# A change to a kernel

A Trainium2 kernel in raw Bass. Each change is traced through the code before it is run; then its result is given, and at the end why.

## The inputs

From the reference program:

~~~python
D_MODEL = 1024
BATCH = 1
SEQ = 1024
DEPTH = 1
GLA_HEADS = 4
GLA_DK = 64
GLA_DV = 128
GLA_QK_DIM = GLA_HEADS * GLA_DK
GLA_V_DIM = GLA_HEADS * GLA_DV
GATE_RANK = 16
GATE_NORMALIZER = 16.0
CHUNK = 64
CONV_DIM = 512
CONV_WIDTH = 3
IN_SPLITS = (GLA_QK_DIM, GLA_QK_DIM, GLA_V_DIM, GLA_V_DIM, GATE_RANK, CONV_DIM, CONV_DIM, CONV_DIM)
IN_DIM = sum(IN_SPLITS)
MIX_DIM = GLA_V_DIM + CONV_DIM
FFN_HIDDEN = int(math.ceil(8 * D_MODEL / 3 / 256) * 256)
PLE_DIM = 256
NORM_EPS = 1e-6
D_MIX = D_MODEL
HEAD_DIM = 64
W_A = D_MIX // 4
W_B = D_MIX // 4
W_C = D_MIX - W_A - W_B
N_HEADS_A = W_A // HEAD_DIM
N_Q_HEADS = W_C // HEAD_DIM
GQA_GROUP = 4
N_KV_HEADS = N_Q_HEADS // GQA_GROUP
KV_W = N_KV_HEADS * HEAD_DIM
CHUNK_2 = 128
CONV_WIDTH_2 = 31
CONV_PAD = CONV_WIDTH_2 // 2
WINDOW = 128
BLOCK = 128
N_BUCKETS = 32
MAX_DISTANCE = 128
LN_EPS = 1e-5
NEG_INF = -1e30
DEEPNORM_ALPHA = (2 * DEPTH) ** 0.25
DEEPNORM_BETA = (8 * DEPTH) ** -0.25
def setup_inputs(seed=0):
    out = dict(first_inputs(seed))
    for name, value in second_inputs(seed + 1).items():
        if name != "x":
            out[name + "_2"] = value
    return out
def setup_inputs(seed=0):
    import zlib
    import numpy as np
    out = dict(_drawn_inputs(seed))
    spreads = {}
    factors = {'b_gate': 3.565,
     'gn_g': 3.135,
     'ln3_g': 8.0,
     'ln_in_b_2': 2.77,
     'gmlp_ln_g_2': 8.0,
     'gmlp_ln_b_2': 51.005,
     'b_spatial_2': 6.169,
     'conv_b_2': 8.0,
     'conv_ln_g_2': 8.0,
     'conv_ln_b_2': 39.028,
     'attn_sink_2': 64.0,
     'rel_bias_2': 5.439,
     'post_ln_b_2': 2.737}
    for name, (base, spread) in spreads.items():
        noise = np.random.default_rng([zlib.crc32(name.encode()), seed]).standard_normal(out[name].shape)
        drawn = base * np.exp(spread * noise) if base else spread * noise
        out[name] = __import__('jax').numpy.asarray(drawn.astype(out[name].dtype))
    for name, factor in factors.items():
        out[name] = (out[name] * factor).astype(out[name].dtype)
    return out
~~~

## The kernel

This version passes the check below. Parts that the changes do not touch are left out, as marked.

~~~python
import math
from contextlib import ExitStack
import concourse.bass as bass
from concourse import mybir
import numpy as np
F32 = mybir.dt.float32
F32R = mybir.dt.float32r
I32 = mybir.dt.int32
ALU = mybir.AluOpType
ACT = mybir.ActivationFunctionType
AX_X = mybir.AxisListType.X
P = 128
T = 1024
HT = 512
D = 1024
KT = D // P
SLOT = KT * P
GLA_H, DK, DV = 4, 64, 128
QK_TILES = GLA_H * DK // P
NCH = T // P
LEVELS = 7
GROUPS1 = 3
RANK = 16
# ... lines 24 to 32 left out
BAND = 3 * P
# ... lines 34 to 62 left out
PARTS = KT - 1
class Tick:
    def __init__(self, eng, sem):
        self.eng, self.sem, self.base, self.k, self.i, self.per = eng, sem, 0, 0, None, 0
    def enter(self, i, per, start=0):
        self.base, self.k, self.i, self.per, self.start = self.base + self.k - start * per, 0, i, per, start
# ... lines 69 to 78 left out
    def wait(self, value=None):
        self.eng.wait_ge(self.sem, self.now() if value is None else value)
def build(nc, x_t, p_t, weights, vec, w_gate_up, consts, masks, onehot, window, rel_bias, w_sp, rows, b_sp, bias_scratch,
          out):
    with ExitStack() as ctx:
        def sem(name):
            return ctx.enter_context(nc.semaphore(name))
# ... lines 86 to 88 left out
        def at(name, kb, shape, dt=F32):
# ... lines 90 to 95 left out
        R = at("R", 184, [P, T])
        sq = at("sq", 188, [P, 2, T])
        acc = at("acc", 196, [P, T])
        C0 = 200
        ident = at("ident", C0, [P, P])
        ones = at("ones", C0 + 0.5, [P, P])
# ... lines 102 to 116 left out
        E = at("E", 104, [P, LEVELS + 2, QK_TILES, P])
# ... lines 118 to 124 left out
        on = at("on", 198, [P, GLA_H, DV])
# ... lines 126 to 134 left out
        acc2 = at("acc2", 120, [P, T])
        mean = at("mean", 124, [P, T])
# ... lines 137 to 141 left out
        acc3, mean2 = at("acc3", 32, [P, T]), at("mean2", 36, [P, T])
# ... lines 143 to 152 left out
        bias = [at("bias0", 8, [P, 4, BAND]), at("bias1", 24, [P, 4, BAND])]
# ... lines 154 to 170 left out
        G = [ctx.enter_context(nc.psum_tensor(f"G{i}", [P, T], F32)) for i in range(2)]
        U = ctx.enter_context(nc.psum_tensor("U", [P, 4, HT], F32))
        U01 = U[:, 0:2, :].rearrange("p a n -> p (a n)")
        U23 = U[:, 2:4, :].rearrange("p a n -> p (a n)")
        S_bank = [U[:, 0, :], U[:, 1, :], G[1][:, 0:HT], G[1][:, HT:T]]
        vec_in, const_in, const2_in, bias_in, x_back, p_in, stored, fvec_out = map(
            sem, ("vec_in", "const_in", "const2_in", "bias_in", "x_back", "p_in", "stored", "fvec_out"))
        x_in = [sem(f"x_in{k}") for k in range(KT)]
        w_in = [sem(f"w_in{u}") for u in range(2)]
        w_hi_done, w_split, w_used = map(sem, ("w_hi_done", "w_split", "w_used"))
        acc_done = sem("acc_done")
        acc_free = [sem(f"acc_free{u}") for u in range(2)]
        op_hi, op_lo = sem("op_hi"), sem("op_lo")
        sq_done, sum_done = sem("sq_done"), sem("sum_done")
        stat_done, root_done, norm_done = map(sem, ("stat_done", "root_done", "norm_done"))
        act_tick, dve_tick = sem("act_tick"), sem("dve_tick")
        f_done, fv_done, ones_done, low_done = map(sem, ("f_done", "fv_done", "ones_done", "low_done"))
        logit_done, sp_done, la_done, cum_done, vtr_done, V_done, sg_done = map(
            sem, ("logit_done", "sp_done", "la_done", "cum_done", "vtr_done", "V_done", "sg_done"))
        D_done, E_done, K_done, kdt_done, kdT_done, lvl_done, lvl_used = map(
            sem, ("D_done", "E_done", "K_done", "kdt_done", "kdT_done", "lvl_done", "lvl_used"))
        o_done, kv_done, st_done, rt_done, on_done, ot_done, out_free, cu_done, tap_done = map(
# ... lines 193 to 198 stand in the diff
            sem, ("yb_done", "avt_done", "avtok_done", "bag_done", "vrt_done", "vn_done", "mixa_done", "ua_done",
                  "cvt_done", "Vt_done"))
        csum_done, cstat, cmean, cd_done, csq, crt, cn_done, csilu, cs_done = map(
            sem, ("csum_done", "cstat", "cmean", "cd_done", "csq", "crt", "cn_done", "csilu", "cs_done"))
        k0_done, k_hi_done, q_hi_done = map(sem, ("k0_done", "k_hi_done", "q_hi_done"))
        k_lo_done = [sem(f"k_lo_done{g}") for g in range(2)]
        qs_done, s_done, sb_done, nm_done, p_done, es_done, pt_done, pT_done, pv_done, oN_done, oT_done, yc_done = map(
            sem, ("qs_done", "s_done", "sb_done", "nm_done", "p_done", "es_done", "pt_done", "pT_done", "pv_done",
                  "oN_done", "oT_done", "yc_done"))
# ... lines 208 to 213 stand in the diff
            return range(3 * grp, min(3 * grp + 3, LEVELS + 1))
        def col(name, j=0):
            return vecs[:, bass.ds(VEC[name] + j, 1)]
        def f(ap):
            return ap.bitcast(F32)
# ... lines 219 to 221 left out
        def _(sp):
# ... lines 223 to 230 left out
            small = [(ones, consts[:, P:2 * P]), (oneh, onehot), (relb, rel_bias), (win, window), (ident, consts[:, 0:P]),
                     (tri, consts[:, 2 * P:3 * P]), (wgu, w_gate_up)]
            for dst, src in small:
                sp.dma_start(dst[:, :], src).then_inc(const_in, 16)
# ... lines 235 to 247 left out
        def keys_lo(eng, g):
            own, other = rows_of(g)
            eng.wait_ge(k_hi_done, 2 * g + 2)
            eng.tensor_tensor(k_lo[g][own, :], ck[own, :], f(k_hi[g][own, :]), ALU.subtract).then_inc(k_lo_done[g], 1)
            eng.wait_ge(k_lo_done[g], 1)
            eng.tensor_tensor(k_lo[g][other, :], ck[own, :], f(k_hi[g][own, :]), ALU.subtract).then_inc(k_lo_done[g], 1)
        @block.gpsimd
        def _(pool):
            def split(u, s, dst, wait=True):
                pool.wait_ge(w_in[u], s * 8 + (16 if u == 0 else 8))
                if wait:
# ... lines 259 to 261 left out
                pool.tensor_scalar(hi, raw[:, u, :], 1.0, None, ALU.mult).then_inc(w_hi_done, 1)
                pool.wait_ge(w_hi_done, s + 1)
                pool.tensor_tensor(lo, raw[:, u, :], f(hi), ALU.subtract).then_inc(w_split, 1)
            bufs = [(w_hi[:, u, :], w_lo[:, u, :]) for u in range(2)]
            split(0, 0, bufs[0], wait=False)
            split(1, 1, bufs[1], wait=False)
# ... lines 268 to 270 left out
            def subtract_mean(n, m):
                pool.wait_ge(mean_done, n)
                for k in range(KT // 2, KT):
                    pool.tensor_tensor(h[:, k, :], h[:, k, :], m[:, :], ALU.subtract).then_inc(cen_done, 1)
            subtract_mean(2, mean)
            split(0, S_IN2 + 1, bufs[0])
            split(1, S_IN2 + 2, (w3_hi[:, :], w3_lo[:, :]), wait=False)
# ... lines 278 to 304 left out
        def _(pe):
            def three(u, c, n, g, hi, lo, k, start, stop, first=False, last=None):
                wh, wl = (w[:, c * P:(c + 1) * P] for w in ((w_hi[:, u, :], w_lo[:, u, :]) if u < 2 else (w3_hi, w3_lo)))
                for w, x, s0, s1 in ((wh, hi, start, False), (wh, lo, False, False), (wl, hi, False, stop)):
                    for b in range(2):
                        mm = pe.matmul(G[g][:, b * HT:(b + 1) * HT], w, x[:, k, b * HT:(b + 1) * HT], start=s0, stop=s1)
                        if first:
                            mm.then_inc(w_used, 1)
                            first = False
                if last is not None:
                    mm.then_inc(last, 1)
            def gemm(u, s, a, g, hi, lo, op=None, free=True, before=None):
# ... lines 317 to 319 left out
                for k in range(KT):
# ... lines 321 to 324 left out
                    three(u, k, KT, g, hi, lo, k, k == 0, k == KT - 1,
                          first=(k == 0 and not (isinstance(s, int) and s == 0)),
# ... lines 327 to 335 left out
            def sums(dst, src, what=stat_done, start=True, stop=True, used=False):
                for b in range(2):
                    mm = pe.matmul(dst[:, b * HT:(b + 1) * HT], ones[:, :], src[:, b * HT:(b + 1) * HT],
                                   start=start, stop=stop)
                    if used and b == 0:
                        mm.then_inc(w_used, 1)
                if stop:
                    mm.then_inc(what, 1)
# ... lines 344 to 354 left out
            for c in range(NCH):
                mm = pe.matmul(U[:, c // 2, c % 2 * 256:c % 2 * 256 + 256], glT[0:RANK + 1, c * P:(c + 1) * P], wgu[:, :],
                               start=True, stop=True)
            mm.then_inc(logit_done, 1)
            def turn_v(j):
                pe.wait_ge(acc_free[1], j + S_VG // 2 + 1)
                for c in range(NCH):
                    mm = pe.transpose(U01[:, c * P:(c + 1) * P], vT[:, c * P:(c + 1) * P], ident[:, :])
# ... lines 363 to 365 left out
            for j in range(QK_TILES):
                for c in range(NCH):
                    mm = pe.matmul(U[:, 2 * j + c // 4, c % 4 * P:(c % 4 + 1) * P], la[:, c, j * P:(j + 1) * P], tri[:, :],
# ... lines 369 to 381 left out
            with pe.Fori(0, 2) as i:
# ... lines 383 to 392 left out
                def scores(m, grp):
# ... lines 394 to 397 left out
                    if grp == GROUPS1 - 1:
                        pe.wait_ge(st_done, c + 1)
                        for j in range(QK_TILES):
                            mm = pe.transpose(U[:, 3, j * P:(j + 1) * P], E[:, LEVELS, j, :], ident[:, :])
                        mm.then_inc(kdt_done, 1)
                    pe.wait_ge(lvl_used, GROUPS1 * c + grp + 1)
                    for l in levels(grp):
                        at_col = l % 3 * P
                        if l < LEVELS:
                            for j in range(QK_TILES):
                                mm = pe.matmul(U[:, j, at_col:at_col + P], E[:, l, j, :], qt[:, l, j, :, :].rearrange("p r n -> p (r n)"),
                                          start=True, stop=True)
                            continue
                        for hd in range(GLA_H):
                            r, j = slice(64 * (hd % 2), 64 * (hd % 2) + 64), hd // 2
                            mm = pe.matmul(U[:, hd % 2, at_col + j * P:at_col + (j + 1) * P], kc[r, j, :], qc[r, j, :], start=True, stop=True)
                    mm.then_inc(lvl_done, 1)
                def outputs(m):
# ... lines 416 to 419 left out
                    for j in range(QK_TILES):
                        pe.matmul(U[:, 2, j * 2 * DV:(j + 1) * 2 * DV], qh[:, m % 2, j, :], state[:, j, :],
                                  start=True, stop=False)
                        for r in range(2):
                            hd = 2 * j + r
                            vv = V[:, bass.ds(c, 1), hd * DV:(hd + 1) * DV].rearrange("p a n -> p (a n)")
                            mm = pe.matmul(U[:, 2, hd * DV:(hd + 1) * DV], Ssb[:, m % 2, r, j, :], vv, start=False, stop=(r == 1))
                    mm.then_inc(o_done, 1)
                    for j in range(QK_TILES):
                        vv = V[:, bass.ds(c, 1), j * 2 * DV:(j + 1) * 2 * DV].rearrange("p a n -> p (a n)")
                        mm = pe.matmul(U[:, 3, j * 2 * DV:(j + 1) * 2 * DV], kdT[:, j, :], vv, start=True, stop=True)
                    mm.then_inc(kv_done, 1)
                def turn_o(m):
                    pe.wait_ge(on_done, 4 * i + m + 1)
                    for hd in range(GLA_H):
                        mm = pe.transpose(U[:, 2, hd * P:(hd + 1) * P], on[:, hd, :], ident[:, :])
                    mm.then_inc(ot_done, 1)
# ... lines 437 to 446 left out
            for n, k in enumerate(order):
                pe.wait_ge(op_lo, KT + n + 1)
                three(1, k, KT, 1, B_hi, B_lo, k, n == 0, n == KT - 1, first=(n == 0),
# ... lines 450 to 454 left out
            def up(s, a, first=False):
                for n in range(4):
                    u = (n + 1) % 2
                    gemm(u, s + n, a + (n + 1) // 2, u, A_hi, A_lo, op=2 * KT if first and n == 0 else None)
                    if first and n == 0:
                        pe.wait_ge(sum_done, 2 * KT)
                        sums(U01, acc)
# ... lines 462 to 465 left out
            up(S_FFN, C_FFN // 2, first=True)
# ... lines 467 to 475 left out
            pe.wait_ge(sum_done, 3 * KT)
            sums(U01, acc)
            gemm4(0, S_PROJ + 1, C_PROJ // 2 + 2, 1, p_hi, p_lo, 0)
            gemm(1, S_PLE, C_PLE // 2, 1, A_hi, A_lo, op=3 * KT)
            gemm(0, S_PLE + 1, C_PLE // 2 + 1, 0, A_hi, A_lo)
# ... lines 481 to 499 stand in the diff
            a2 = C_IN2 // 2
            for k in range(KT):
                for u in (1, 0):
                    if k == 0:
                        pe.wait_ge(w_split, S_IN2 + 2 - u)
                        pe.wait_ge(acc_free[u], a2 + 1 - u)
                    pe.wait_ge(op_lo, 4 * KT + k + 1)
                    three(u, k, KT, u, B_hi, B_lo, k, k == 0, k == KT - 1, first=(k == KT - 1 and u == 0),
# ... lines 508 to 516 left out
            for j in range(2):
                for c in range(NBLK):
                    mm = pe.transpose((U01, U23)[j][:, c * P:(c + 1) * P], avT[:, j, c * P:(c + 1) * P], ident[:, :])
            mm.then_inc(avt_done, 1)
# ... lines 521 to 523 left out
            sums(U01, t1, cstat)
# ... lines 525 to 527 left out
            sums(U23, t1, cstat)
# ... lines 529 to 531 left out
            for c in range(NBLK):
                mm = pe.transpose(U01[:, c * P:(c + 1) * P], cvT[:, c * P:(c + 1) * P], ident[:, :])
            mm.then_inc(cvt_done, 1)
# ... lines 535 to 538 left out
            for j in range(2):
                if j == 0:
                    dst = U23
                else:
                    dst = U01
                    pe.wait_ge(Vt_done, 1)
                for c in range(NBLK):
                    for r in range(2):
                        hd = 2 * j + r
                        mm = pe.matmul(dst[64 * r:64 * r + 64, c * P:(c + 1) * P], vn[:, c, hd * HD:(hd + 1) * HD],
                                       wsp[:, hd, :], start=True, stop=True)
                mm.then_inc(mixa_done, 1)
# ... lines 551 to 564 left out
            def turn_weights(n, par, hd, nkb):
# ... lines 566 to 569 left out
                for kb in range(nkb):
                    mm = pe.transpose(G[0][:, hd % 2 * HT + kb * P:hd % 2 * HT + (kb + 1) * P],
                                      sS[:, par, hd, kb * P:(kb + 1) * P], ident[:, :])
                mm.then_inc(pt_done, 1)
            def values(n, par, hd, nkb, kb0):
# ... lines 575 to 578 left out
                for kb in range(nkb):
                    vv = Vt[:, bass.ds(kb0 + kb, 1), (hd // 4) * HD:(hd // 4) * HD + HD].rearrange("p a n -> p (a n)")
                    mm = pe.matmul(U[:, 2 + par, c0:c0 + HD], pT[:, hd % 2, kb, :], vv, start=(kb == 0), stop=(kb == nkb - 1))
                mm.then_inc(pv_done, 1)
            def turn_att(n, par):
                pe.wait_ge(oN_done, n + 1)
                for j in range(4):
                    mm = pe.transpose(U[:, 2 + par, j * P:(j + 1) * P], oN[:, j * P:(j + 1) * P], ident[:, :])
                mm.then_inc(oT_done, 1)
# ... lines 588 to 608 left out
                weigh(2 * i + 1, 1, 3, 2 * i, BAND), weigh(2 * i + 2, 0, 3, 2 * i + 1, BAND)
            weigh(5, 1, 3, 4, 2 * P), weigh(6, 0, 3, 5), weigh(7, 1, 2, 6), turn_att(7, 1)
            gemm(1, S_OUT2, C_OUT2 // 2, 1, B_hi, B_lo, op=5 * KT)
            gemm(0, S_OUT2 + 1, C_OUT2 // 2 + 1, 0, B_hi, B_lo)
            gemm(1, S_OUT2 + 2, C_OUT2 // 2 + 1, 1, B_hi, B_lo, before=lambda: shift_sum(PARTS + 1, acc3))
            gemm(0, S_OUT2 + 3, C_OUT2 // 2 + 2, 0, B_hi, B_lo)
# ... lines 615 to 621 stand in the diff
            def squares(src, u, last_wait, scale=1.0):
                act.wait_ge(sum_done, last_wait)
                act.nop(nofuse=True)
                act.activation(sq[:, u, :], src, ACT.Square, scale=scale).then_inc(sq_done, 1)
            act.wait_ge(vec_in, 16)
            for k in range(KT):
                act.wait_ge(x_in[k], 16)
                act.activation(A_hi[:, k, :], h[:, k, :], ACT.Copy, scale=col("ln1", k)).then_inc(op_hi, 1)
# ... lines 630 to 634 left out
            def root(n, src, scale, eps, dst=R, at_stat=None):
                act.wait_ge(stat_done, at_stat)
                act.activation(dst[:, :], src, ACT.Sqrt, bias=col(eps), scale=scale).then_inc(root_done, 1)
            root(1, U01, 1.0 / D, "eps", at_stat=1)
# ... lines 639 to 641 left out
            act.dma_start(bias_scratch, fvec[:, :].unsqueeze(1).broadcast_to([HEADS2, P, 512])).then_inc(fvec_out, 16)
            act.wait_ge(fvec_out, 16)
            logits = U[:, :, :].rearrange("p a n -> p (a n)")
# ... lines 645 to 647 left out
            tick.wait()
            tick(act.activation(sp_flat, sp_flat, ACT.Exp, scale=-1.0))
            tick.wait()
            act.activation(sp_flat, sp_flat, ACT.Ln, bias=col("one")).then_inc(sp_done, 1)
# ... lines 652 to 655 left out
            def values(j):
                act.wait_ge(vtr_done, j + 1)
                act.nop(nofuse=True)
                act.activation(V[:, :, bass.ds(j * DV, DV)], U01.rearrange("p (c n) -> p c n", c=NCH), ACT.Copy).then_inc(V_done, 1)
# ... lines 660 to 666 left out
            with act.Fori(0, 2) as i:
                tick.enter(i, 4 * 5)
                def decays(m):
# ... lines 670 to 672 left out
                    for dst, src in ((kc, kT), (qc, qT)):
                        act.activation(dst[:, :, :], src[:, :, bass.ds(c * P, P)], ACT.Copy)
# ... lines 675 to 678 left out
                def turned(m):
                    act.wait_ge(kdt_done, 4 * i + m + 1)
                    act.activation(kdT[:, :, :].rearrange("p j n -> p (j n)"), U[:, 3, 0:QK_TILES * P], ACT.Copy).then_inc(kdT_done, 1)
                def rms(m):
                    act.wait_ge(o_done, 4 * i + m + 1)
                    for hd in range(GLA_H):
                        tick.wait()
                        tick(act.activation(osq[:, :], U[:, 2, hd * DV:(hd + 1) * DV], ACT.Square, accum_out=ms[:, hd:hd + 1]))
                    tick.wait()
                    act.activation(rs[:, :], ms[:, :], ACT.Sqrt, bias=col("eps"), scale=1.0 / DV).then_inc(rt_done, 1)
                def first_tap(jj):
                    act.wait_ge(cu_done, 2 * i + jj + 1)
                    act.nop(nofuse=True)
                    act.activation(tile(y, 2 * i + jj), cu[:, :], ACT.Copy, scale=col("conv", 2 * i + jj + 2 * 4)).then_inc(tap_done, 1)
# ... lines 693 to 699 left out
            for k in (4, 5, 6, 7, 0, 1, 2, 3):
# ... lines 701 to 704 left out
                src = y[:, k - 4, :] if k >= 4 else sgo[:, k, :]
                act.activation(B_hi[:, k, :], src, ACT.Copy).then_inc(op_hi, 1)
# ... lines 707 to 711 left out
            with act.Fori(0, 4) as i:
                for u in range(2):
                    act.wait_ge(acc_free[1 - u], i + (C_OUT + u) // 2 + 1)
                    act.nop(nofuse=True)
                    act.activation(tile(A_hi, 2 * i + u), tile(h, 2 * i + u), ACT.Copy, scale=col("ln2", 2 * i + u)).then_inc(op_hi, 1)
                    squares(tile(h, 2 * i + u), u, 2 * i + KT + u - 1)
            root(2, U01, 1.0 / D, "eps", at_stat=2)
# ... lines 719 to 733 left out
            with act.Fori(0, 4) as i:
                for u in range(2):
                    act.wait_ge(acc_free[1 - u], i + (C_PROJ - 8 + u) // 2 + 1)
                    act.nop(nofuse=True)
                    act.activation(tile(A_hi, 2 * i + u), tile(h, 2 * i + u), ACT.Copy, scale=col("ln3", 2 * i + u)).then_inc(op_hi, 1)
# ... lines 739 to 746 left out
            root(3, U01, 1.0 / D, "eps", at_stat=3)
# ... lines 748 to 752 left out
            def token_mean(n, dst, features):
                act.wait_ge(stat_done, n)
                act.activation(dst[:, :], U01, ACT.Copy, scale=1.0 / features).then_inc(mean_done, 1)
# ... lines 756 to 760 left out
            token_mean(4, mean, 2 * P)
# ... lines 762 to 764 left out
            with act.Fori(1, 4) as i:
                for u in range(2):
                    k, e = 2 * i + u, 4 * i + 2 * u + E3
                    sigmoid(k, i, u)
                    squares(tile(h, k), 0, e - 1, rms)
                    act.wait_ge(d_done, k + 1)
# ... lines 771 to 777 stand in the diff
                act.activation(tile(h, k), tile(h, k), ACT.Identity, bias=col("lnin_b", k), scale=col("lnin_g", k)).then_inc(x2_done, 1)
                act.wait_ge(x2_done, k + 1)
                act.nop(nofuse=True)
                act.activation(tile(B_hi, k), tile(h, k), ACT.Copy).then_inc(op_hi, 1)
            def read(n, dst, func, scale=1.0):
                g = (n + 1) % 2
# ... lines 784 to 801 left out
            for j in range(2):
                act.activation(vn[:, :, j * P:(j + 1) * P], (U01, U23)[j].rearrange("p (c n) -> p c n", c=NBLK), ACT.Copy).then_inc(avtok_done, 1)
# ... lines 804 to 806 left out
            act.activation(vrs[:, :], bag[:, :, 1:2].rearrange("p c n -> p (c n)"), ACT.Sqrt, bias=col("ln_eps")).then_inc(vrt_done, 1)
            act.wait_ge(cstat, 1)
            act.activation(t1[:, :], U01, ACT.Copy, scale=1.0 / CH2).then_inc(cmean, 1)
# ... lines 810 to 817 left out
            act.activation(t2[:, :], U23, ACT.Sqrt, bias=col("ln_eps"), scale=1.0 / CH2).then_inc(crt, 1)
            read(18, cg[:, 0, :], ACT.Silu)
            read(19, cg[:, 1, :], ACT.Silu)
            for j in range(2):
                act.wait_ge(cn_done, j + 1)
                act.activation(co[:, j, :], co[:, j, :], ACT.Silu, bias=col("cln_b", j), scale=col("cln_g", j)).then_inc(csilu, 1)
            act.wait_ge(cvt_done, 1)
            act.activation(Vt[:, :, :].rearrange("p c n -> p (c n)"), U01, ACT.Copy).then_inc(Vt_done, 1)
# ... lines 826 to 829 left out
            for g in range(2):
                act.dma_start(bias[g][:, :, :], bias_view[:, 4 * g:4 * g + 4, :]).then_inc(bias_in, 16)
# ... lines 832 to 837 left out
            def exps(n, par, hd, width):
# ... lines 839 to 841 left out
                act.activation(s, s, ACT.Exp, bias=nm[:, par, hd:hd + 1], accum_out=den[:, par, hd:hd + 1]).then_inc(p_done, 1)
# ... lines 843 to 863 left out
            for k in range(KT):
                src = ua[:, k, :] if k < 2 else co[:, k - 2, :] if k < 4 else cg[:, k - 4, :]
                act.activation(B_hi[:, k, :], src, ACT.Copy).then_inc(op_hi, 1)
            token_mean(7, mean2, 2 * P)
            for k in range(2):
                act.wait_ge(d_done, KT + k + 1)
                squares(h[:, k, :], k, 5 * KT + k - 1)
            with act.Fori(1, 4) as i:
                for u in range(2):
                    act.wait_ge(d_done, 2 * i + KT + u + 1)
# ... lines 874 to 880 stand in the diff
                act.activation(tile(h, k), tile(h, k), ACT.Identity, bias=col("post_b", k), scale=col("post_g", k)).then_inc(fin_done, 1)
        @block.vector
        def _(dve):
            tick = Tick(dve, dve_tick)
            def read_out(a, g, dst):
                dve.wait_ge(acc_done, a + 1)
                dve.tensor_tensor(dst, G[g][:, :], R[:, :], ALU.mult).then_inc(acc_free[g], 1)
            def inverse(n, dst=R):
                dve.wait_ge(root_done, n)
                dve.reciprocal(dst[:, :], dst[:, :]).then_inc(norm_done, 1)
            def clear(t):
                tick(dve.memset(t, 0.0))
                tick.wait()
            def add_square(u, e, e_sq):
                dve.wait_ge(sq_done, e_sq + 1)
                dve.wait_ge(sum_done, e)
                dve.tensor_tensor(acc[:, :], acc[:, :], sq[:, u, :], ALU.add).then_inc(sum_done, 1)
            def low(dst_hi, dst_lo, k_hi, k_lo, src, n, gain=None, done=None):
                dve.wait_ge(op_hi, n + 1)
                if gain is None:
                    ins = dve.tensor_tensor(tile(dst_lo, k_lo), src, f(tile(dst_hi, k_hi)), ALU.subtract)
                else:
                    ins = dve.scalar_tensor_tensor(tile(dst_lo, k_lo), src, gain, f(tile(dst_hi, k_hi)), ALU.mult, ALU.subtract)
                ins.then_inc(op_lo, 1)
            dve.memset(glT[0:RANK + 1, :], 1.0).then_inc(ones_done, 1)
            clear(acc[:, :])
            dve.wait_ge(vec_in, 16)
            for k in range(KT):
                low(A_hi, A_lo, k, k, h[:, k, :], k, col("ln1", k))
# ... lines 910 to 913 left out
            dve.tensor_tensor(fvec[:, :], U[0:HEADS2, 2, :], win[:, :], ALU.add).then_inc(fv_done, 1)
            inverse(1)
            tick.wait()
            dve.wait_ge(norm_done, 1)
            dve.wait_ge(acc_free[0], 1)
            dve.tensor_tensor(glT[0:RANK, :], glT[0:RANK, :], R[0:RANK, :], ALU.mult).then_inc(low_done, 1)
            dve.wait_ge(acc_free[1], 1)
            tick(dve.tensor_tensor(kT[:, 0, :], kT[:, 0, :], R[:, :], ALU.mult))
            read_out(S_KQ + 1, 0, kT[:, 1, :])
            for j in range(QK_TILES):
                s = S_KQ + QK_TILES + j
                dve.wait_ge(acc_done, s + 1)
                dve.scalar_tensor_tensor(qT[:, j, :], G[s % 2][:, :], DK ** -0.5, R[:, :], ALU.mult, ALU.mult).then_inc(acc_free[s % 2], 1)
            dve.wait_ge(sp_done, 1)
            dve.scalar_tensor_tensor(la[:, :, :].rearrange("p a n -> p (a n)"), U[:, :, :].rearrange("p a n -> p (a n)"), 0.0,
                                     sp_t[:, :, :].rearrange("p a n -> p (a n)"), ALU.min, ALU.subtract).then_inc(la_done, 1)
# ... lines 930 to 940 left out
            tick.wait()
            dve.memset(Ssb[:, :, :, :, :], 0.0).then_inc(lvl_used, 1)
            dve.memset(state[:, :, :], 0.0).then_inc(st_done, 1)
            with dve.Fori(0, 2) as i:
# ... lines 945 to 979 left out
                def collect(m, grp):
# ... lines 981 to 983 left out
                    for l in levels(grp):
                        src = U[:, 0:2, l % 3 * P:l % 3 * P + (P if l < LEVELS else QK_TILES * P)]
                        if l < LEVELS:
                            hw = 64 >> l
                            dst = Ssb[:, m % 2, :, :, :].rearrange("p r j (b two n) -> p r j b two n", two=2, n=hw)[:, :, :, :, 1, :]
                            src = src.rearrange("p j (r b n) -> p r j b n", r=2, n=hw)
                            mask = lmask[:, l, :].rearrange("p (b n) -> p b n", n=hw).unsqueeze(1).unsqueeze(1)
                            mask = mask.broadcast_to([P, 2, QK_TILES, 64 // hw, hw])
                        else:
                            dst, src = Ssb[:, m % 2, :, :, :], src.rearrange("p r (j n) -> p r j n", j=QK_TILES)
# ... lines 994 to 1040 left out
                def conv_out(jj):
# ... lines 1042 to 1044 left out
                    dve.tensor_tensor(yj, yj, G[1 - n % 2][:, :], ALU.mult).then_inc(acc_free[1 - n % 2], 1)
# ... lines 1046 to 1060 left out
            clear(acc[:, :])
            dve.wait_ge(x_back, 16)
            with dve.Fori(0, 4) as i:
                for u in range(2):
# ... lines 1065 to 1068 left out
                    low(A_hi, A_lo, k, k, tile(h, k), 2 * KT + k, col("ln2", k))
                    add_square(u, KT + k, KT + k)
            inverse(2)
            dve.wait_ge(norm_done, 2)
# ... lines 1073 to 1075 left out
            def hidden(n, half, kk, buf):
                dve.wait_ge(sa_done, n + kk + 1)
                dve.wait_ge(acc_free[0], half + kk + 2)
                dve.tensor_tensor(ft[:, kk, 1, :], ft[:, kk, 1, :], ft[:, kk, 0, :], ALU.mult).then_inc(hid_done, 1)
                dve.wait_ge(hid_hi, n + kk + 1)
                dve.tensor_tensor(B_lo[:, 2 * buf + kk, :], ft[:, kk, 1, :], f(B_hi[:, 2 * buf + kk, :]), ALU.subtract).then_inc(hid_lo, 1)
# ... lines 1082 to 1087 left out
            for k in range(2):
                dve.wait_ge(p_hi_done, k + 1)
                dve.tensor_tensor(p_lo[:, k, :], p_raw[:, k, :], f(p_hi[:, k, :]), ALU.subtract).then_inc(p_lo_done, 1)
# ... lines 1091 to 1095 left out
            clear(acc[:, :])
# ... lines 1097 to 1104 left out
            with dve.Fori(0, KT) as k:
                low(A_hi, A_lo, k, k, tile(h, k), 3 * KT + k, col("ln3", k))
            def gate_in(k, i, u):
                dve.wait_ge(sg2_done, k + 1)
                tick(dve.tensor_tensor(gs[:, u, :], gs[:, u, :], tile(pj[u], i), ALU.mult))
                tick.wait()
                dve.tensor_tensor(tile(h, k), tile(h, k), gs[:, u, :], ALU.add).then_inc(h_done, 1)
                dve.wait_ge(h_done, k + 1)
            def centre(k):
# ... lines 1114 to 1128 stand in the diff
            inverse(3)
            clear(acc[:, :])
            dve.wait_ge(norm_done, 3)
            for k in range(2):
                read_out(C_PLE + k, 1 - k, gs[:, k, :])
                gate_in(k, 0, k)
                if k == 0:
                    tick(dve.tensor_scalar(acc2[:, :], h[:, 0, :], col("lnf", 0), None, ALU.mult))
                    tick.wait()
                else:
                    dve.scalar_tensor_tensor(acc2[:, :], h[:, 1, :], col("lnf", 1), acc2[:, :], ALU.mult, ALU.add).then_inc(part_done, 1)
                add_square(k, E3 + k, E3 + k)
            dve.wait_ge(mean_done, 1)
            for k in range(2):
                centre(k)
            unshift(acc2, mean)
            for k in range(2):
                add_square(k, E3 + 2 + k, E3 + 2 + k)
            def next_tile(k, i, u, e, before=True):
                read_out(C_PLE + k, 1 - u, gs[:, u, :])
                if before:
                    dve.wait_ge(d_done, k)
                    dve.wait_ge(part_done, k - 1)
                    dve.tensor_tensor(acc2[:, :], acc2[:, :], tile(h, k - 1), ALU.add).then_inc(part_done, 1)
# ... lines 1153 to 1158 left out
            next_tile(2, 1, 0, E3 + 4, before=False), next_tile(3, 1, 1, E3 + 6)
            with dve.Fori(2, 3) as i:
                tick.enter(i, 2, start=2)
                for u in range(2):
                    next_tile(2 * i + u, i, u, 4 * i + 2 * u + E3)
# ... lines 1164 to 1173 stand in the diff
                    if k:
                        after(k - 1)
                    if k < KT // 2 - 1:
                        less_mean(k + 1, m)
                        tick.wait()
            def low2(k):
                low(B_hi, B_lo, k, k, tile(h, k), 4 * KT + k)
            scaled_half(mean, low2)
# ... lines 1182 to 1187 left out
            for j in range(2):
                projected(2 * j), projected(2 * j + 1)
                dve.tensor_tensor(yb[:, j, :], yb[:, j, :], t1[:, :], ALU.mult).then_inc(yb_done, 1)
            dve.wait_ge(yb_done, 2)
            mid = TAPS2 // 2
            for tap in [mid] + [t for t in range(TAPS2) if t != mid]:
                last = tick.now()
                for j in range(2):
                    w, o = col("conv2", tap * 2 + j), tap - mid
                    if o == 0:
                        tick(dve.tensor_scalar(co[:, j, :], yb[:, j, :], w, col("conv2_b", j), ALU.mult, ALU.add))
                        continue
                    lo, hi = max(0, -o), T - max(0, o)
                    tick.wait(last - 1 + j)
                    tick(dve.scalar_tensor_tensor(co[:, j, lo:hi], yb[:, j, lo + o:hi + o], w, co[:, j, lo:hi], ALU.mult, ALU.add))
            projected(9), projected(10)
            tick(dve.tensor_tensor(ua[:, 0, :], ua[:, 0, :], t2[:, :], ALU.mult))
            projected(11)
            tick(dve.tensor_tensor(ua[:, 1, :], ua[:, 1, :], t1[:, :], ALU.mult))
            tick.wait()
# ... lines 1208 to 1212 left out
            tick.wait()
# ... lines 1214 to 1217 left out
            tick(dve.reciprocal(vrs[:, :], vrs[:, :]))
            tick.wait()
            for c in range(NBLK):
                tick(dve.tensor_scalar(vn[:, c, :], vn[:, c, :], bag[:, c, 0:1], vrs[:, c:c + 1], ALU.subtract, ALU.mult))
            tick.wait()
            gain, shift = (row_t[:, s:s + CH2].unsqueeze(1).broadcast_to([P, NBLK, CH2]) for s in (0, CH2))
            tick(dve.tensor_tensor(vn[:, :, :], vn[:, :, :], gain, ALU.mult))
            tick.wait()
            dve.tensor_tensor(vn[:, :, :], vn[:, :, :], shift, ALU.add).then_inc(vn_done, 1)
            dve.wait_ge(cmean, 1)
            for j in range(2):
                dve.tensor_tensor(co[:, j, :], co[:, j, :], t1[:, :], ALU.subtract).then_inc(cd_done, 1)
# ... lines 1230 to 1233 left out
            tick.wait()
            for j in range(2):
                dve.tensor_tensor(co[:, j, :], co[:, j, :], t2[:, :], ALU.mult).then_inc(cn_done, 1)
            projected(4), projected(5)
            for j in range(2):
                dve.wait_ge(csilu, j + 1)
                dve.tensor_tensor(co[:, j, :], co[:, j, :], bgs[:, j, :], ALU.mult).then_inc(cs_done, 1)
# ... lines 1241 to 1281 left out
            def divided(n, par):
# ... lines 1283 to 1287 left out
                dve.tensor_tensor(oN[:, :].rearrange(heads, j=4, half=2), U[:, 2 + par, :].rearrange(heads, j=4, half=2),
                                  over, ALU.mult).then_inc(oN_done, 1)
            def gate(n, par):
                dve.wait_ge(oT_done, n + 1)
                g = cg[:, :, bass.ds(n * P, P)]
                dve.tensor_tensor(g, g, U[:, 2 + par, :].rearrange("p (j n) -> p j n", j=4), ALU.mult).then_inc(yc_done, 1)
# ... lines 1294 to 1323 left out
            for k in range(KT):
                src = ua[:, k, :] if k < 2 else co[:, k - 2, :] if k < 4 else cg[:, k - 4, :]
                low(B_hi, B_lo, k, k, src, 5 * KT + k)
            dve.wait_ge(op_lo, 6 * KT)
            clear(acc[:, :])
            dve.wait_ge(x2_done, KT)
            def summed(k, i, u):
                dve.wait_ge(acc_done, C_OUT2 + k + 1)
                dve.scalar_tensor_tensor(tile(h, k), tile(h, k), ALPHA, G[1 - u][:, :], ALU.mult, ALU.add).then_inc(acc_free[1 - u], 1)
                dve.wait_ge(acc_free[1 - u], i + (C_OUT2 + u) // 2 + 1)
            def centre2(k):
                dve.tensor_tensor(tile(h, k), tile(h, k), mean2[:, :], ALU.subtract).then_inc(d_done, 1)
            def sum_in(k, u):
                if not (isinstance(k, int) and k == KT - 1):
                    dve.wait_ge(d_done, k + KT + 1)
                    dve.wait_ge(part_done, k + PARTS)
                    dve.tensor_tensor(acc3[:, :], acc3[:, :], tile(h, k), ALU.add).then_inc(part_done, 1)
                add_square(u, k + 5 * KT, k + 5 * KT)
            summed(0, 0, 0), summed(1, 0, 1)
            dve.tensor_tensor(acc3[:, :], h[:, 0, :], h[:, 1, :], ALU.add).then_inc(part_done, 1)
            dve.wait_ge(mean_done, 3)
            for k in range(2):
                centre2(k)
            dve.wait_ge(part_done, PARTS + 1)
            unshift(acc3, mean2)
            for k in range(2):
                add_square(k, 5 * KT + k, 5 * KT + k)
            with dve.Fori(1, 3) as i:
                for u in range(2):
                    k = 2 * i + u
                    summed(k, i, u), centre2(k), sum_in(k, u)
# ... lines 1355 to 1362 stand in the diff
                scaled(k)
def kernel(**inputs):
    import concourse.bacc as bacc
    from concourse.bass_utils import run_bass_kernel_spmd
    a = {name: np.asarray(v, dtype=None) for name, v in inputs.items()}
    def feature_major(x, n):
# ... lines 1369 to 1375 left out
    slots = [slot(np.concatenate([lr, np.zeros((D, P - RANK), w1.dtype)], axis=1))]
# ... lines 1377 to 1408 left out
    vec = np.concatenate([
# ... lines 1410 to 1413 left out
        np.full((P, 1), EPS, f32), np.full((P, 1), LN_EPS, f32), np.full((P, 1), LN_EPS * EPS, f32), np.ones((P, 1), f32)], axis=1)
    assert vec.shape == (P, NVEC)
    pos = np.arange(P)
    consts = np.concatenate([np.eye(P, dtype=f32), np.ones((P, P), f32),
                             np.triu(np.ones((P, P), f32)) / f32.type(16)], axis=1)
# ... lines 1419 to 1451 left out
~~~

## The check

Each version is built for the chip and then run in the instruction-level simulator with its race detector on. The run must end, and the outputs must be finite and agree with the reference within bounds. A version can fail by a data race, a semaphore race, a deadlock, NaN or inf, wrong values, a read of memory that it has not written, or a refusal by the build. The simulator fills memory that was never written with NaN and refuses most reads of bytes that still belong to an earlier tile.

## Change 1, to the kernel above

~~~diff
--- before.py
+++ after.py
@@ -193,6 +193,7 @@
             sem, ("o_done", "kv_done", "st_done", "rt_done", "on_done", "ot_done", "out_free", "cu_done", "tap_done"))
         sa_done, hid_done, hid_hi, hid_lo, p_hi_done, p_lo_done, sg2_done, h_done = map(
             sem, ("sa_done", "hid_done", "hid_hi", "hid_lo", "p_hi_done", "p_lo_done", "sg2_done", "h_done"))
+        rows_done = sem("rows_done")
         part_done, mean_done, d_done, cen_done, var_done, n_done, x2_done = map(
             sem, ("part_done", "mean_done", "d_done", "cen_done", "var_done", "n_done", "x2_done"))
         yb_done, avt_done, avtok_done, bag_done, vrt_done, vn_done, mixa_done, ua_done, cvt_done, Vt_done = map(
@@ -208,6 +209,9 @@
         fin_done = sem("fin_done")
         def tile(t, j):
             return t[:, bass.ds(j, 1), :].rearrange("p a n -> p (a n)")
+        QT, QP = T // 4, P // 4
+        var_q, msq_q, inv_q = (R[:, i * QT:(i + 1) * QT] for i in range(3))
+        quarters = [(slice(g * QP, (g + 1) * QP), slice(g * QT, (g + 1) * QT)) for g in range(4)]
         def rows_of(g):
             return slice(HD * g, HD * g + HD), slice(HD - HD * g, P - HD * g)
         def levels(grp):
@@ -481,19 +485,27 @@
             def shift_sum(n, src):
                 pe.wait_ge(part_done, n)
                 sums(U01, src)
-            def last_sums(src, n_part, n_d, n_sum, used=False):
+            def last_sums(src, n_part, n_d, n_sum, n_mean, n_norm, used=False):
                 pe.wait_ge(part_done, n_part)
                 sums(U01, src, stop=False, used=used)
                 pe.wait_ge(d_done, n_d)
                 sums(U01, h[:, KT - 1, :], start=False)
                 pe.wait_ge(sum_done, n_sum)
-                sums(U23, acc)
+                for parts, tokens in quarters:
+                    mm = pe.matmul(U[parts, 2, 0:QT], ones[:, 0:QP], acc[:, tokens], start=True, stop=True)
+                mm.then_inc(stat_done, 1)
+                pe.wait_ge(mean_done, n_mean)
+                pe.wait_ge(norm_done, n_norm)
+                for parts, tokens in quarters:
+                    first = ident[:, parts.start:parts.start + 1].broadcast_to([P, P])
+                    mm = pe.matmul(U01[:, tokens], first, inv_q, start=True, stop=True)
+                mm.then_inc(rows_done, 1)
             gemm(1, S_PLE + 2, C_PLE // 2 + 1, 1, A_hi, A_lo, before=lambda: shift_sum(1, acc2))
             gemm(0, S_PLE + 3, C_PLE // 2 + 2, 0, A_hi, A_lo)
             with pe.Fori(2, 4) as i:
                 gemm(1, 2 * i + S_PLE, i + C_PLE // 2, 1, A_hi, A_lo)
                 gemm(0, 2 * i + S_PLE + 1, i + C_PLE // 2 + 1, 0, A_hi, A_lo)
-            last_sums(acc2, PARTS, KT, 5 * KT, used=True)
+            last_sums(acc2, PARTS, KT, 5 * KT, 2, 4, used=True)
             def pair(s, a, op=None):
                 gemm(1, s, a, 1, B_hi, B_lo, op=op)
                 gemm(0, s + 1, a + 1, 0, B_hi, B_lo)
@@ -615,7 +627,7 @@
             with pe.Fori(2, 4) as i:
                 gemm(1, 2 * i + S_OUT2, i + C_OUT2 // 2, 1, B_hi, B_lo)
                 gemm(0, 2 * i + S_OUT2 + 1, i + C_OUT2 // 2 + 1, 0, B_hi, B_lo)
-            last_sums(acc3, 2 * PARTS, 2 * KT, 6 * KT)
+            last_sums(acc3, 2 * PARTS, 2 * KT, 6 * KT, 4, 5)
         @block.scalar
         def _(act):
             tick = Tick(act, act_tick)
@@ -771,7 +783,7 @@
                     squares(tile(h, k), 1, e)
             token_mean(5, mean, D)
             act.wait_ge(var_done, 1)
-            act.activation(R[:, :], R[:, :], ACT.Sqrt, bias=col("ln_rms_eps")).then_inc(root_done, 1)
+            act.activation(var_q, var_q, ACT.Sqrt, bias=col("ln_rms_eps")).then_inc(root_done, 1)
             with act.Fori(0, KT) as k:
                 act.wait_ge(n_done, k + 1)
                 act.nop(nofuse=True)
@@ -874,7 +886,7 @@
                     squares(tile(h, 2 * i + u), u, 2 * i + 5 * KT + u - 1)
             token_mean(8, mean2, D)
             act.wait_ge(var_done, 2)
-            act.activation(R[:, :], R[:, :], ACT.Sqrt, bias=col("ln_eps")).then_inc(root_done, 1)
+            act.activation(var_q, var_q, ACT.Sqrt, bias=col("ln_eps")).then_inc(root_done, 1)
             with act.Fori(0, KT) as k:
                 act.wait_ge(n_done, k + KT + 1)
                 act.nop(nofuse=True)
@@ -1114,15 +1126,17 @@
                 dve.scalar_tensor_tensor(tile(h, k), tile(h, k), col("lnf", k), mean[:, :], ALU.mult, ALU.subtract).then_inc(d_done, 1)
             def unshift(total, shift):
                 dve.scalar_tensor_tensor(total[:, :], shift[:, :], -2.0, total[:, :], ALU.mult, ALU.add).then_inc(part_done, 1)
-            def factor(n_mean, n_stat, n_root, m, free):
+            def factor(n_mean, n_stat, n_root, m, n_rows):
                 dve.wait_ge(mean_done, n_mean)
-                tick(dve.tensor_tensor(free[:, :], m[:, :], m[:, :], ALU.mult))
+                for parts, tokens in quarters:
+                    tick(dve.tensor_tensor(msq_q[parts, :], m[parts, tokens], m[parts, tokens], ALU.mult))
                 dve.wait_ge(stat_done, n_stat)
                 tick.wait()
-                dve.scalar_tensor_tensor(R[:, :], U23, 1.0 / D, free[:, :], ALU.mult, ALU.subtract).then_inc(var_done, 1)
+                dve.scalar_tensor_tensor(var_q, U[:, 2, 0:QT], 1.0 / D, msq_q, ALU.mult, ALU.subtract).then_inc(var_done, 1)
                 less_mean(0, m)
-                inverse(n_root)
-                tick.wait()
+                dve.wait_ge(root_done, n_root)
+                dve.reciprocal(inv_q, var_q).then_inc(norm_done, 1)
+                dve.wait_ge(rows_done, n_rows)
             def less_mean(k, m):
                 tick(dve.tensor_tensor(h[:, k, :], h[:, k, :], m[:, :], ALU.subtract))
             E3 = 3 * KT
@@ -1164,10 +1178,9 @@
                 tick.leave(1)
             next_tile(6, 3, 0, E3 + 12), next_tile(7, 3, 1, E3 + 14)
             add_square(1, E3 + 15, E3 + 15)
-            factor(2, 6, 4, mean, acc2)
-            dve.wait_ge(norm_done, 4)
+            factor(2, 6, 4, mean, 1)
             def scaled(k):
-                dve.tensor_tensor(tile(h, k), tile(h, k), R[:, :], ALU.mult).then_inc(n_done, 1)
+                dve.tensor_tensor(tile(h, k), tile(h, k), U01, ALU.mult).then_inc(n_done, 1)
             def scaled_half(m, after):
                 for k in range(KT // 2):
                     scaled(k)
@@ -1355,8 +1368,7 @@
             for u in range(2):
                 k = KT - 2 + u
                 summed(k, 3, u), centre2(k), sum_in(k, u)
-            factor(4, 9, 5, mean2, acc3)
-            dve.wait_ge(norm_done, 5)
+            factor(4, 9, 5, mean2, 2)
             scaled_half(mean2, lambda k: None)
             dve.wait_ge(cen_done, KT)
             with dve.Fori(KT // 2, KT) as k:
~~~

### Trace

1. The diff, hunk by hunk.
- Semaphore `rows_done` is added.
- QT=256 and QP=32. `var_q`, `msq_q` and `inv_q` are R columns 0:256, 256:512 and 512:768. `quarters` pairs partitions 32g..32g+31 with tokens 256g..256g+255.
- `last_sums`: the U23 sum becomes four matmuls into U bank 2, columns 0:256, by quadrant, with one `stat_done`. PE then waits on `mean_done` and `norm_done`, writes four matmuls into U01 and increments `rows_done`. The calls pass (2, 4) and (4, 5).
- ACT: both Sqrt calls now work on `var_q` only.
- `factor`: four quadrant squares go to `msq_q`, and the variance to `var_q`. The reciprocal goes to `inv_q`. `tick.wait()` and the outer `norm_done` waits are gone, and a `rows_done` wait is added.
- `scaled` multiplies by U01 instead of R. The calls pass rows 1 and 2.

2. Sum matmuls. lhsT `ones[:, 0:QP]` is [128,32], rhs `acc[:, tokens]` is [128,256], and out `U[parts, 2, 0:QT]` is [32,256]. For g=0 the output is partitions 0:32, for g=3 it is 96:128. Is a start at partition 96 legal? The Trainium skill's TensorE page lists output start partitions 0/32/64/96 as column tiles, with a 16-tile packing measured. Each output is 1 KiB in one bank. Each start=True clears its own quadrant's bits in bank 2 and nothing else. All 128 partitions of bank 2, columns 0:256, are written. Full K=128 is used, so no two row tiles collide.

3. Earlier users of bank 2. The replaced `sums(U23, acc)` stood after the same `sum_done` wait and covered banks 2 and 3. The new write is a subset at the same place on PE. No wait was removed ahead of it.

4. Mean squares. `m[parts, tokens]` holds a token mean that is equal on every partition, since `token_mean` copies a ones-matmul result. For g=1, `msq_q[32:64, :]` gets the squared mean of tokens 256..511. Both inputs and the output start in the same quadrant, so no cross-quadrant input pair arises. Four ticks are counted instead of one; `tick.wait()` uses the running count, so all four are complete before the variance instruction. That instruction reads one PSUM operand and one SBUF operand, both [128,256]. Layouts agree: partition 32g+r, column n is token 256g+n on both sides.

5. Is writing `msq_q` into R earlier than before a hazard? In the first phase R is read by `read_out(C_PLE + k, ...)` on DVE itself. The last of these, for tile 7, lies before `gate_in` waits on `sg2_done` and `h_done`, hence before `factor`. In the second phase `summed` and `centre2` do not use R. The write used to follow `stat_done` 9 and now follows `mean_done` 4, itself after `stat_done` 8. No printed reader sits in that gap. Some ACT and DVE lines are left out.

6. Counts, first phase. `stat_done`: roots 1, 2, 3; shift 4; the sum with h[7] gives 5; the new last matmul gives 6. `token_mean(5)` raises `mean_done` to 2. DVE passes `mean_done` 2 and `stat_done` 6 and raises `var_done` to 1. ACT's Sqrt raises `root_done` to 4, and the reciprocal raises `norm_done` from 3 to 4. PE passes and raises `rows_done` to 1, then DVE continues.
Second phase: stat 7, 8, 9; mean 3, 4; var 2; root 5; norm 5; rows 2. All match the arguments.

7. Can PE's new wait close a cycle? PE increments `stat_done` 6 before it waits. ACT and DVE need nothing further from PE until `rows_done`. Pool's `subtract_mean` needs only `mean_done`. The chain runs PE, DVE, ACT, DVE, PE, DVE with each increment ahead of the wait that depends on it. It ends.

8. Broadcast matmuls. For g=2, `first` is column 64 of ident repeated 128 times at step 0. out[m,n] = sum over k of ident[k,64]·inv_q[k,n] = inv_q[64,n], the factor of token 512+n. U01[:, 512:768] is bank 1, columns 0:256. g=3 starts bank 1 again and clears bits only; no accumulation follows, so the g=2 data stays. The other terms are zero times finite values, since `inv_q` is written on all 128 partitions. lhsT keeps the partition step in dim 0 and has a free step of 0; the Trainium skill does not forbid that step. All operands are fp32, so no low-precision rounding enters by dtype.

9. Overwriting U01. Its previous content is read by `token_mean(5)`; PE waits for `mean_done` 2 first. The second use waits for 4. The read is ordered before the write in both.

10. The removed waits. Previously `tick.wait()` ordered `less_mean(0, m)`, which writes h[:,0,:], before `scaled(0)` reads it. Now DVE issues `less_mean(0)`, then the reciprocal, then waits on `rows_done`. Is h[:,0,:] complete? The PSUM page of the Trainium skill makes VectorE strict FIFO with updates fired at completion. The reciprocal follows `less_mean` on that datapath and fires `norm_done`; PE waits on it, and DVE waits on PE. The skill also states that a semaphore or one intervening DVE op removes the stale read, and both are present here. The convolution's `tick.wait(last - 1 + j)` also depends on DVE increments arriving in order. The suspicion closes on `dve.wait_ge(rows_done, n_rows)`.
The old outer `norm_done` wait protected R for `scaled`. That operand is now U01, protected by `rows_done` on the fourth matmul; matmuls complete in order.

11. The reciprocal reads `var_q` after `root_done` and writes separate bytes. PE reads `inv_q` after `norm_done`. Nothing rewrites R before `rows_done`.

12. How long must U01 live? `scaled` reads it for k=0..7. Meanwhile PE runs the `S_IN2` products into G[0] and G[1], which are different banks. The first printed later U01 writes, the avT transposes, come after gemms whose k=7 step waits on `op_lo` 4·KT+8. That `low2(7)` needs B_hi[7], built from `x2_done`, built from `n_done` 8, the last `scaled`. So no overwrite is early. In the second phase PE has nothing after `last_sums`.

13. `scaled` takes one SBUF and one PSUM input of shape [128,1024]. The two-bank PSUM read matches earlier `U01` and `U23` reads. GpSimd touches h and mean only, never PSUM. `acc2` and `acc3` merely lose a scratch use. One semaphore more stays under the 256 on the core, of which some are reserved, by the printed names.

14. Weighing. Arithmetic, counts and orders all hold. The riskiest new access is `scaled(0)` reading h[:,0,:] and U01 without a tick wait, closed by `dve.wait_ge(rows_done, n_rows)` through the reciprocal's `norm_done`. Remaining doubt lies in the step-0 stationary operand, the 32-column outputs at partition 96, and left-out lines. The version is expected to pass.

Verdict before the run: it passes the check (chance of passing: 80 in 100).

### Result

The version passed the check.

## Why change 1 passed

A near version failed with a data race:

~~~text
PsumBankConflict: PSUM bank conflict (core 0): PE WRITE(U) and the earlier PE WRITE(U) both use PSUM bank 4, partitions 0-31, and nothing orders them: the earlier instruction is PE instruction #5562 and engine PE is only synchronized with PE instructions through #5561. PSUM collision: two Tensor Engine matmuls from different row tiles (stationary operands at SBUF partitions 0 and 32, tiling mode 32x128) write the same PSUM bank quadrant (partitions 0-127 and 0-127) without ordering. The PE array runs different row tiles of one tiling mode concurrently; on trn2 this is NRT error 1004 (PSUM_COLLISION) at 4 or more fp32 columns per matmul and silently wrong sums at 1-2 columns.
[cut]
~~~

From that version to this one:

~~~diff
--- before.py
+++ after.py
@@ -498,6 +498,6 @@
                 pe.wait_ge(norm_done, n_norm)
                 for parts, tokens in quarters:
-                    row = slice(parts.start, parts.start + 1)
-                    mm = pe.matmul(U01[:, tokens], ones[row, :], inv_q[row, :], start=True, stop=True)
+                    first = ident[:, parts.start:parts.start + 1].broadcast_to([P, P])
+                    mm = pe.matmul(U01[:, tokens], first, inv_q, start=True, stop=True)
                 mm.then_inc(rows_done, 1)
             gemm(1, S_PLE + 2, C_PLE // 2 + 1, 1, A_hi, A_lo, before=lambda: shift_sum(1, acc2))
~~~

The likeliest break is the spread of `inv_q` into `U01`. Quarters 0 and 1 both write U's first bank, columns 0:256 and 256:512, on all 128 partitions.

The near version took `ones[row, :]` and `inv_q[row, :]` with `row` one partition at 0, 32, 64 or 96. Those K=1 matmuls sit in different row tiles. The message names stationary operands at partitions 0 and 32, tiling mode 32x128, both writing PSUM bank 4. These are likely quarters 0 and 1, since `G` takes banks 0 to 3. It numbers the earlier instruction #5562 and says that PE is synchronized only through #5561; it does not number the later one.

The rule stands in the message and on the Trainium skill's PSUM page, which agree: different row tiles must not write one bank quadrant at the same time. Disjoint columns do not help.

The passing lines, `first = ident[:, parts.start:parts.start + 1].broadcast_to([P, P])` with the whole `inv_q`, contract over all 128 partitions, so every matmul starts at partition 0 and uses one full row tile. The one-hot column selects partition 0, 32, 64 or 96 arithmetically. The other 127 terms must be finite. They are, because `factor` fills `var_q` and `inv_q` on every partition. The PE wait on `norm_done` orders that write before the read.

The trace in hindsight. The forecast was right. Step 8 came nearest: it worked out the one-hot selection over the full contraction and the finite unused rows. It never asked about row tiles there; only step 2 did, for the sum matmuls ("no two row tiles collide"). Step 14 named `scaled(0)` as the riskiest access instead.

Step 13 is false: "GpSimd touches h and mean only". Pool's `split` also reads `raw` and writes the weight halves, none of it in PSUM.

Step 13's semaphore total and steps 5 and 12 rest partly on left-out lines. The pass settles, for the checker, the step-0 stationary operand and the outputs starting at partition 96. On a chip, both are not run.

To carry over. When a change replaces full-height matmuls by ones whose operands start at different 32-partition rows, check whether their outputs share a PSUM bank quadrant. Selecting the row with a one-hot full-K stationary operand keeps one row tile, provided every unselected row is written and finite.
